# A change to a kernel

A Trainium2 kernel in raw Bass. Each change is traced through the code before it is run; then its result is given, and at the end why.

## The inputs

From the reference program:

~~~python
D_MODEL = 1024
BATCH = 1
SEQ = 1024
DEPTH = 1
DEC_BATCH = 8
DEC_SEQ = 1
PAST_LEN = 8192
PAGE_SIZE = 128
LRU_W = D_MODEL
LRU_HEADS = 16
LRU_BLOCK = LRU_W // LRU_HEADS
LRU_C = 8.0
CONV_W = 4
SSD_INNER = D_MODEL
SSD_HEADS = 16
SSD_HEAD_DIM = SSD_INNER // SSD_HEADS
SSD_GROUPS = 2
SSD_STATE = 128
SSD_CHUNK = 128
SSD_CONV_DIM = SSD_INNER + 2 * SSD_GROUPS * SSD_STATE
MIX_W = LRU_W + SSD_INNER
IN_COLS = 2 * LRU_W + SSD_INNER + SSD_CONV_DIM + SSD_HEADS
SPLITS = (LRU_W, 2 * LRU_W, 2 * LRU_W + SSD_INNER, 2 * LRU_W + SSD_INNER + SSD_CONV_DIM)
N_EXPERT_GROUPS = 4
EXPERTS_PER_GROUP = 8
N_EXPERTS = N_EXPERT_GROUPS * EXPERTS_PER_GROUP
TOP_K = 2
D_FF_EXPERT = D_MODEL // 2
MOE_BLOCK = 128
N_MOD = 6
LN_EPS = 1e-5
RMS_EPS = 1e-6
kernel_name = 'hymba_rglru_ssd_hmoe_step'
~~~

The reference program's inputs, by name, type and shape:

~~~text
x_prompt: float32 [1, 1024, 1024]
x_sample: float32 [8, 1, 1024]
c_prompt: float32 [1, 1024]
c_sample: float32 [8, 1024]
state_lru_conv: float32 [1, 8, 3, 1024]
state_lru_h: float32 [1, 8, 1024]
state_ssd_conv: float32 [1, 8, 3, 1536]
state_ssd: float32 [1, 8, 16, 64, 128]
w_ada: float32 [1, 1024, 6144]
b_ada: float32 [1, 6144]
w_in: float32 [1, 1024, 4624]
lru_conv_w: float32 [1, 4, 1024]
lru_conv_b: float32 [1, 1024]
lru_wa: float32 [1, 16, 64, 64]
lru_ba: float32 [1, 16, 64]
lru_wx: float32 [1, 16, 64, 64]
lru_bx: float32 [1, 16, 64]
lru_lambda: float32 [1, 1024]
lru_norm_g: float32 [1, 1024]
ssd_conv_w: float32 [1, 4, 1536]
ssd_conv_b: float32 [1, 1536]
ssd_dt_bias: float32 [1, 16]
ssd_a_log: float32 [1, 16]
ssd_d: float32 [1, 16]
ssd_norm_g: float32 [1, 1024]
w_out: float32 [1, 2048, 1024]
ln1_g: float32 [1, 1024]
ln1_b: float32 [1, 1024]
w_rg: float32 [1, 1024, 4]
b_rg: float32 [1, 4]
w_re: float32 [1, 1024, 32]
b_re: float32 [1, 32]
w_gate: float32 [1, 32, 1024, 512]
w_up: float32 [1, 32, 1024, 512]
w_down: float32 [1, 32, 512, 1024]
ln2_g: float32 [1, 1024]
ln2_b: float32 [1, 1024]
~~~

## The kernel

This version passes the check below. Parts that the changes do not touch are left out, as marked.

~~~python
from contextlib import ExitStack
import numpy as np
import concourse.bass as bass
from concourse import mybir
F32 = mybir.dt.float32
F32R = mybir.dt.float32r
I32 = mybir.dt.int32
U32 = mybir.dt.uint32
ALU = mybir.AluOpType
ACT = mybir.ActivationFunctionType
AX = mybir.AxisListType
P = 128
D = 1024
KT = D // P
SEQ = 1024
NT = SEQ // P
DEC = 8
CONV = 4
HEADS = 16
HD = 64
# ... lines 21 to 25 left out
NE = 32
NG = 4
EG = NE // NG
FF = 512
CAP = 32
NOV = 64
NMOD = 6
TE = SEQ + DEC * CONV
# ... lines 34 to 39 left out
class Chain:
    def __init__(self, eng, sem, base=0):
        self.eng, self.sem, self.base, self.n = eng, sem, base, 0
    def __call__(self, ins):
        self.n += 1
        ins.then_inc(self.sem, 1)
        self.eng.wait_ge(self.sem, self.base + self.n)
def build_step(nc, x_prompt, x_sample, c_prompt, c_sample, state_lru_conv, state_lru_h, state_ssd_conv,
               state_ssd, w_ada, b_ada, w_in, lru_conv_w, lru_conv_b, lru_wa, lru_ba, lru_wx, lru_bx,
               lru_lambda, lru_norm_g, ssd_conv_w, ssd_conv_b, ssd_dt_bias, ssd_a_log, ssd_d,
               ssd_norm_g, w_out, ln1_g, ln1_b, w_rg, b_rg, w_re, b_re, w_gate, w_up, w_down,
               ln2_g, ln2_b, y_prompt, y_sample, prompt_lru_conv, prompt_lru_h, prompt_ssd_conv,
               prompt_ssd, sample_lru_conv, sample_lru_h, sample_ssd_conv, sample_ssd):
    ctx = ExitStack()
    def sb(name, shape, dt=F32, scope=None):
        return (scope or ctx).enter_context(nc.sbuf_tensor(name, shape, dt))
    def dram(name, shape, dt=F32):
        return nc.dram_tensor(name, shape, dt, kind="Internal").ap()
    with ctx:
        NTT = NT + 1
        NBLK = NE + NOV + 8
        NO_TOKEN = 4096
        QW = P // CAP
        DQ = D // QW
        mod_d = dram("mod_d", [1 + DEC, NMOD * D])
        x_d = dram("x_d", [KT, P, TE])
        z_d = dram("z_d", [KT, P, TE])
        y_d = dram("y_d", [2 * KT, P, SEQ])
        acs_d = dram("acs_d", [NT, HEADS * P])
        bcs_d = dram("bcs_d", [4, DEC * P])
        xp1_d = dram("xp1_d", [SEQ + DEC, D])
        v_d = dram("v_d", [SEQ + DEC, D])
        f_d = dram("f_d", [2 * (SEQ + DEC), D])
# ... lines 73 to 78 left out
        eidx = sb("eidx", [P, NE])
        qidx = sb("qidx", [P, NBLK])
# ... lines 81 to 87 left out
        PS = ctx.enter_context(nc.psum_tensor("PS", [P, 8, 512], F32))
        WORDS, SPLIT = 47640, 23936
        BIG = 2 * KT * TE + 4 * D
        upper_scope = ExitStack()
        upper = sb("upper", [P, WORDS - SPLIT], scope=upper_scope)
        upper_scope.close()
        wo_scope = ExitStack()
        wo_raw = sb("wo_raw", [P, 2 * KT * D], scope=wo_scope)
# ... lines 96 to 102 stand in the diff
        wss = [big[:, 2 * KT * TE + 2048 * b:2 * KT * TE + 2048 * b + 2048].rearrange("p (s k c) -> p s k c", s=2, k=KT)
               for b in range(2)]
        first = ExitStack()
        wdts = sb("wdts", [P, 2, KT, HEADS], F32R, scope=first)
        sb("upper_end", [P, WORDS - SPLIT - BIG - 2 * KT * HEADS], scope=first)
        arena = sb("arena", [P, SPLIT], scope=first)
        exd = sb("exd", [P, KT, 2 * DEC], scope=first)
        Dch = sb("Dch", [P, KT], scope=first)
        def at(off, *dims, parts=P, base=None):
            n = int(np.prod(dims))
            a = base
            if base is None:
                a, off = (arena, off) if off < SPLIT else (upper, off - SPLIT)
            assert off + n <= a.shape[1], (off, dims)
            v = a[0:parts, off:off + n]
            if len(dims) == 2:
                v = v.rearrange("p (a b) -> p a b", a=dims[0])
            if len(dims) == 3:
                v = v.rearrange("p (a b c) -> p a b c", a=dims[0], b=dims[1])
            assert len(dims) < 4
            return v
        PT2 = sb("PT2", [P, XT, 29], scope=first)
        cur2 = [sb(f"cur2{b}", [P, 29], scope=first) for b in range(2)]
        cso = sb("cso", [P, KT + XT, 27], scope=first)
        hso = sb("hso", [P, KT, 9], scope=first)
        ssT = sb("ssT", [P, 2, KT, 9], scope=first)
        spl = sb("spl", [P, KT, 2], scope=first)
        dtr = sb("dtr", [P, 8, NT + 1, HEADS], scope=first)
        DT, DTA, ACS, TOT, CD, DXW = [dtr[:, i, :, :] for i in range(6)]
        wdt = sb("wdt", [P, KT, HEADS], scope=first)
        dtb = sb("dtb", [P, 2, HEADS], scope=first)
        Dh = sb("Dh", [HEADS, 1], scope=first)
        bada4 = sb("bada4", [P, 3, 512], scope=first)
        lnst = sb("lnst", [P, 2, 16], scope=first)
        sm = sb("sm", [P, 8, 24], scope=first)
# ... lines 138 to 144 left out
        xt.append(at(22912, D, parts=DEC))
        cin, cs = [at(1024 * i, D, parts=9) for i in range(2)]
        prow = at(8448, D, parts=42)
        prow2 = at(9472, XBC, parts=29)
# ... lines 149 to 184 left out
        def sem(name):
            s = nc.alloc_semaphore(name)
            in_first.append(s)
            return s
# ... lines 189 to 285 left out
        vector_once = sem("vector_once")
# ... lines 287 to 297 left out
        with nc.Block() as block:
            @block.sync
            def _(sp):
                sp.dma_start(cin[0:1, :], c_prompt).then_inc(c_loaded, 16)
                sp.dma_start(cin[1:9, :], c_sample).then_inc(c_loaded, 16)
                def load_w(col, b):
                    sp.dma_start(wsl[b], win_t[:, :, bass.ds(col, P)]).then_inc(w_loaded[b], 16)
# ... lines 305 to 325 left out
                sp.dma_start(dtb[:, 0, :], ssd_dt_bias[0:1, :].to_broadcast([P, HEADS])).then_inc(small_loaded, 16)
                sp.dma_start(dtb[:, 1, :], ssd_a_log[0:1, :].to_broadcast([P, HEADS])).then_inc(small_loaded, 16)
# ... lines 328 to 394 left out
            def _(gp):
# ... lines 396 to 406 left out
                for g in range(4):
                    gp.dma_start(badaP[32 * g:32 * g + 32, :, :],
                                 b_ada[:, 0:2 * D].rearrange("a (s c i n) -> s i a c n", s=2, c=4, i=2)[g // 2, g % 2]
                                 .to_broadcast([32, 4, P])).then_inc(bada_loaded, 16)
                gp.dma_start(xt[NT], x_sample[:, 0, :]).then_inc(xt_loaded[NT], 16)
                for dst, src in ((prow[0:4, :], lru_conv_w[0]), (prow[4:5, :], lru_conv_b),
# ... lines 413 to 417 left out
                    gp.dma_start(dst, src).then_inc(rows_loaded, 16)
                for dst, src in ((prow2[0:4, :], ssd_conv_w[0]), (prow2[4:5, :], ssd_conv_b),
                                 (prow2[5:29, :], state_ssd_conv[0].rearrange("b k n -> (b k) n"))):
                    gp.dma_start(dst, src).then_inc(rows2_loaded, 16)
# ... lines 422 to 429 left out
                gp.iota(itmp[:, 0:NBLK], pattern=[[1, NBLK]], base=0, channel_multiplier=0).then_inc(gc, 1)
                gp.iota(tokid, pattern=[[QW * P, NTT]], base=0, channel_multiplier=QW).then_inc(gc, 1)
# ... lines 432 to 434 left out
                step(gp.affine_select(out=tokv[:, :], in_=tokv[:, :], compare_op=ALU.is_ge, fill=0.0,
                                      base=SEQ + DEC - 1, pattern=[[-P, NTT]], channel_multiplier=-1))
                step(gp.tensor_copy(tokS[:, 0, :], tokv[:, :]))
                step(gp.tensor_scalar(tokS[:, 1, :], tokv[:, :], float(QW * (SEQ + DEC)), None, ALU.add))
                step(gp.affine_select(out=tokS[:, 1, :], in_=tokS[:, 1, :], compare_op=ALU.is_ge, fill=0.0,
                                      base=SEQ + DEC - 1, pattern=[[-P, NTT]], channel_multiplier=-1))
                gp.tensor_scalar(desc[:, :], itmp[:, 0:EG], -1.0, float(EG), ALU.mult, ALU.add).then_inc(gpsimd_once, 1)
                gp.tensor_copy(eidx[:, :], itmp[:, 0:NE]).then_inc(gpsimd_once, 1)
                gp.tensor_copy(qidx[:, :], itmp[:, :]).then_inc(gpsimd_once, 1)
                gp.wait_ge(vector_once, CT_READY)
                gp.memset(uT[:, :, SEQ:TE], 0.0).then_inc(gpsimd_once, 1)
# ... lines 446 to 448 left out
                with gp.Fori(0, 4) as i:
                    for b in range(2):
# ... lines 451 to 454 left out
                        gp.sem_inc(pool_gate, 1)
# ... lines 456 to 472 left out
                gp.dma_start(xS, x_d[:, :, SEQ:TE].rearrange("k p t -> p k t")).then_inc(xS_loaded, 16)
# ... lines 474 to 508 left out
                gp.dma_start(zS, z_d[:, :, SEQ:TE].rearrange("k p t -> p k t")).then_inc(zS_loaded, 16)
# ... lines 510 to 521 left out
                for j in range(NT):
# ... lines 523 to 526 left out
                    gp.dma_start(y_d[j], yl[:, 0:SEQ]).then_inc(yl_stored, 16)
# ... lines 528 to 532 left out
            def _(act):
# ... lines 534 to 554 left out
                def conv_tile(b, r, t):
# ... lines 556 to 566 left out
                    act.activation(cso[:, bass.ds(t + KT, 1), 0:3].rearrange("p a k -> p (a k)"),
                                   xb2[b][:, SEQ:SEQ + 3], ACT.Copy).then_inc(al, 1)
# ... lines 569 to 639 left out
                for j in range(NT):
# ... lines 641 to 660 left out
                    act.activation(cso[:, j, 0:3], xbl[:, SEQ:SEQ + 3], ACT.Copy).then_inc(al, 1)
# ... lines 662 to 701 left out
            def _(pe):
# ... lines 703 to 850 left out
                for j in range(NT):
# ... lines 852 to 878 left out
                    for h in range(HEADS):
# ... lines 880 to 882 left out
                        dst = PS[q:q + HD, 6 + k // 4, P * (k % 4):P * (k % 4) + P]
# ... lines 884 to 907 left out
            def _(ve):
# ... lines 909 to 1063 left out
                def s_step(k):
# ... lines 1065 to 1074 left out
                    ve.tensor_reduce(yr[:, k, :], t2t, AX.X, ALU.add).then_inc(yr_ready, 1)
# ... lines 1076 to 1119 left out
                def mask_products(j):
                    ve.wait_ge(cb_mm, j + 1)
                    ve.tensor_tensor(CBm, PS[:, 6, 0:2 * P].rearrange("p (g l) -> p g l", g=2),
                                     tri[:, :].unsqueeze(1).to_broadcast([P, 2, P]), ALU.mult).then_inc(cbm_ready, 1)
                st = Chain(ve, vl, 36)
                for j in range(NT):
# ... lines 1126 to 1144 left out
                    for g in range(2):
                        ve.tensor_tensor(SEG[:, 8 * g:8 * g + 8, :], SEG[:, 8 * g:8 * g + 8, :],
                                         CBm[:, g:g + 1, :].to_broadcast([P, 8, P]), ALU.mult).then_inc(m_ready, 1)
                    for g in range(2):
                        ve.tensor_tensor(ER[:, 8 * g:8 * g + 8, :], ER[:, 8 * g:8 * g + 8, :],
                                         BC[:, 2 + g:3 + g, j * P:(j + 1) * P].to_broadcast([P, 8, P]),
# ... lines 1151 to 1190 left out
                    st(ve.tensor_copy(hso[:, j, 0:1], thr[:, SEQ - 1:SEQ]))
# ... lines 1192 to 1195 left out
                    ve.tensor_copy(yS[:, j, :], yl[:, S0:TE:CONV]).then_inc(ys_copied, 1)
                    if j + 1 < NT:
                        w_low(1, 11 + j, wraw[1])
                ve.wait_ge(ys_copied, NT)
# ... lines 1200 to 1208 stand in the diff
        sel = sb("sel", [P, 2, DEC])
        wr = sb("wr", [P, KT, 36])
        brb = sb("brb", [P, 36])
        Lg = sb("Lg", [P, NTT, 36])
        gat = sb("gat", [P, 2, NTT])
# ... lines 1214 to 1222 stand in the diff
        mv2 = [sb(f"mv2{b}", [P, 2]) for b in range(2)]
# ... lines 1224 to 1231 stand in the diff
            return at(off, *dims, base=t)
        WH = [split(low, 2048 + D * i, D) for i in range(2 * KT)]
        WL = [split(big, D * i, D) for i in range(2 * KT)]
        wraw_o = [at(D * i, D, base=wo_raw) for i in range(2 * KT)]
# ... lines 1236 to 1240 left out
        rowint = at4(4480, P).bitcast(I32)
        V, vT, O = at2(0, D), at2(1024, KT, P), at2(2048, D)
        R0 = 3072
        gate1, ln1g, ln1b, sc2, sh2 = [at2(R0 + 1024 * i, D) for i in range(5)]
        X = [at2(8192 + 1024 * b, D) for b in range(2)]
        ysq = at2(10240, KT, P)
        dpart = at4(3584, 512)
        ysD4 = at2(11264, 2, 2, 32)
        ysDq = at2(11392, 2 * KT, DEC)
        gtmp = [at2(R0 + 2048 + NE * NTT * i, NTT, NE) for i in range(7)]
        gon = at(10240, 4 * NTT, EG, base=arena2).rearrange("p (a t) e -> p a t e", a=4)
        cnt = at2(10528, 6, NE)
# ... lines 1253 to 1275 stand in the diff
        gc = sem("gpsimd_step")
        icur_ready = sem("icur_ready")
        eT_mm = sem("eT_mm")
        xT_ready = sem("xT_ready")
# ... lines 1280 to 1286 left out
        rows2n_loaded = sem("rows2n_loaded")
# ... lines 1288 to 1290 left out
        fin_ready = sem("fin_ready")
        fstat_ready = sem("fstat_ready")
        fvar_ready = sem("fvar_ready")
        fstd_ready = sem("fstd_ready")
# ... lines 1295 to 1302 stand in the diff
        gu_mm = sem("gu_mm")
        down_mm = sem("down_mm")
        xg_loaded = [sem(f"xg_loaded{b}") for b in range(2)]
        yo_stored = [sem(f"yo_stored{b}") for b in range(2)]
        f_loaded = [sem(f"f_loaded{s}") for s in range(RING)]
        xf_loaded = [sem(f"xf_loaded{t}") for t in range(NTT)]
# ... lines 1309 to 1325 left out
        pa_mm = sem("pa_mm")
# ... lines 1327 to 1343 left out
        xp1_stored = [sem(f"xp1_stored{b}") for b in range(2)]
# ... lines 1345 to 1348 left out
        (RANK_MM, TOKT_MM, CTL_MM, TOKS_MM) = \
            (1, 2, 3, 4)
        vector_once = sem("vector_once")
        (RSEL_READY, A_READY, RANK_READY, APART_READY, UNIT_READY, IDX_READY, CTL_READY, IDXS_READY) = \
            (2, 4, 5, 6, 7, 8, 9, 10)
        scalar_once = sem("scalar_once")
        (REXP_READY,) = \
# ... lines 1356 to 1362 stand in the diff
        ORDER = [0, 1, 2, 3, NT, 4, 5, 6, 7]
        POS = {t: q for q, t in enumerate(ORDER)}
        QD = POS[NT]
        def rows_of(q):
# ... lines 1367 to 1369 left out
        def half_done(eng, h):
            eng.wait_ge(pb_mm if h % 2 else pa_mm, POS[h // 2] + 1)
        with nc.Block() as block:
            @block.sync
            def _(sp):
# ... lines 1375 to 1380 left out
                def load_x(q):
                    if q >= 2:
                        sp.wait_ge(v_ready, q - 1)
                        sp.wait_ge(xp1_stored[q % 2], 16 * (q // 2))
                    if q == QD:
                        sp.dma_start(X[q % 2][0:DEC, :], x_sample[:, 0, :]).then_inc(xr_loaded[q % 2], 16)
                    else:
                        sp.dma_start(X[q % 2], x_prompt[0, first_row(q):first_row(q) + P, :]).then_inc(xr_loaded[q % 2], 16)
# ... lines 1389 to 1395 left out
                for dst, src in ((gate1, mod_d[0:1, 2 * D:3 * D]), (ln1g, ln1_g), (ln1b, ln1_b),
                                 (sc2, mod_d[0:1, 4 * D:5 * D]), (sh2, mod_d[0:1, 3 * D:4 * D])):
                    sp.dma_start(dst, src.to_broadcast([P, D])).then_inc(rows1_loaded, 16)
                    if dst is gate1:
                        load_x(0)
                load_x(1)
                for dst, src in ((wr[:, :, 0:NG], w_rg[0]), (wr[:, :, NG:NG + NE], w_re[0])):
                    sp.dma_start(dst, src.rearrange("(k p) n -> p k n", p=P)).then_inc(wr_loaded, 16)
                sp.dma_start(brb[:, 0:NG], b_rg.to_broadcast([P, NG])).then_inc(wr_loaded, 16)
                sp.dma_start(brb[:, NG:NG + NE], b_re.to_broadcast([P, NE])).then_inc(wr_loaded, 16)
                for q in range(NTT - 1):
                    if q + 1 != QD:
                        for h in (2 * ORDER[q + 1], 2 * ORDER[q + 1] + 1):
                            if h >= 3:
                                load_half(h)
# ... lines 1411 to 1460 stand in the diff
                    for a in range(2):
                        row = a * (SEQ + DEC) + t * P
                        sp.dma_start(f12[t % RING][a][0:rows, :], f_d[row:row + rows, :])\
                            .then_inc(f_loaded[t % RING], 16)
                for b in range(2):
                    sp.wait_ge(yo_stored[b], pairs * 16 + 16)
                for t in range(RING):
                    load_f(t, P)
                for t in range(NTT):
                    if t + RING < NTT:
                        sp.wait_ge(fin_ready, t + 1)
                        load_f(t + RING, P if t + RING < NT else DEC)
                    if t > 0:
                        sp.wait_ge(y_ready, t)
                        sp.dma_start(y_prompt[0, (t - 1) * P:t * P, :], xf[t - 1]).then_inc(y_stored, 16)
                sp.wait_ge(y_ready, NTT)
                sp.dma_start(y_sample[:, 0, :], xf[NT][0:DEC, :]).then_inc(y_stored, 16)
# ... lines 1478 to 1480 left out
            def _(gp):
                step = Chain(gp, gc)
                step(gp.iota(rowint, pattern=[[0, QW], [1, CAP]], base=0, channel_multiplier=0))
                step(gp.tensor_copy(rowidx[:, :], rowint))
                step(gp.iota(lane_int[:, 0:1], pattern=[[1, 1]], base=0, channel_multiplier=1))
# ... lines 1486 to 1493 stand in the diff
                gp.tensor_tensor(sel[:, :, :], ident[:, 0:64].rearrange("p (n r) -> p n r", n=2)[:, :, 0:DEC],
                                 ident[:, 64:128].rearrange("p (n r) -> p n r", n=2)[:, :, 0:DEC], ALU.add).then_inc(sel_made, 1)
                for q in range(NTT):
                    r = rows_of(q)
                    gp.wait_ge(xp1_ready, q + 1)
                    gp.dma_start(xp1_d[first_row(q):first_row(q) + r, :], X[q % 2][0:r, :]).then_inc(xp1_stored[q % 2], 16)
                    if q == QD - 1:
                        gp.dma_start(O[0:DEC, :], mod_d[1:9, 2 * D:3 * D]).then_inc(drow_loaded, 16)
                    if q == QD:
                        gp.dma_start(O[0:DEC, :], mod_d[1:9, 3 * D:4 * D]).then_inc(drow_loaded, 16)
                    gp.wait_ge(v_ready, q + 1)
                    gp.dma_start(v_d[first_row(q):first_row(q) + r, :], V[0:r, :]).then_inc(v_stored, 16)
                    if q == QD - 1:
# ... lines 1507 to 1512 stand in the diff
                for a in range(2):
                    gp.affine_select(out=gtmp[a], in_=gtmp[a], compare_op=ALU.is_ge, fill=0.0, base=SEQ + DEC - 1,
                                     pattern=[[-P, NTT], [0, NE]], channel_multiplier=-1).then_inc(gpsimd_once, 1)
                gp.wait_ge(vector_once, APART_READY)
                gp.tensor_tensor(inblk, inblk, tokS[:, :, :].rearrange("p a t -> p (a t)").unsqueeze(2)
                                 .to_broadcast([P, 2 * NTT, NBLK]), ALU.mult).then_inc(gpsimd_once, 1)
# ... lines 1519 to 1521 left out
                v_q = v_d.rearrange("t (q n) -> (t q) n", q=QW)
                f_q = f_d.rearrange("t (q n) -> (t q) n", q=QW)
                def gather(u, b):
                    gp.wait_ge(icur_ready, u + 1)
                    gp.sem_inc(pool_gate, 1)
                    gp.indirect_dma_start(xg[b], None, v_q, bass.IndirectOffsetOnAxis(ap=icur[b][:, :], axis=0),
                                          bounds_check=QW * (SEQ + DEC) - 1, oob_is_err=False)\
                        .then_inc(xg_loaded[b], 16)
                def scatter(u, b):
                    gp.wait_ge(yo_ready, u + 1)
                    gp.wait_ge(scur_ready, u + 1)
                    gp.sem_inc(pool_gate, 1)
                    gp.indirect_dma_start(f_q, bass.IndirectOffsetOnAxis(ap=scur[b][:, :], axis=0), yo[b], None,
                                          bounds_check=QW * 2 * (SEQ + DEC) - 1, oob_is_err=False)\
# ... lines 1536 to 1538 left out
                gp.wait_ge(vector_once, IDXS_READY)
                pairs = gp.value_load(ctl[0:1, CTL_N:CTL_N + 1], min_val=NE // 2 - 1, max_val=(NE + NOV) // 2 - 1)
# ... lines 1541 to 1550 left out
            def _(act):
# ... lines 1552 to 1571 left out
                def pa_out(q):
                    act.wait_ge(pa_mm, q + 1)
# ... lines 1574 to 1650 left out
                def hb_out(u):
                    act.wait_ge(gu_mm, u * QW + QW)
                    act.wait_ge(hT_mm, u)
                    act.activation(hb, PS[:, 3, 0:FH], ACT.Copy).then_inc(hb_ready, 1)
                def half_tanh(u):
                    act.wait_ge(hT_mm, u + 1)
                    act.wait_ge(h1_ready, u)
                    act.activation(hth, half[:, :, 0, :], ACT.Tanh, scale=0.5).then_inc(hth_ready, 1)
                def y_out(u, j, b):
                    act.wait_ge(down_mm, u + 1)
                    act.wait_ge(yo_stored[b], j * 16)
                    act.activation(yo[b], PS[:, 6, 0:DQ], ACT.Copy).then_inc(yo_ready, 1)
                def gate_copy(u, before):
# ... lines 1664 to 1671 stand in the diff
                                           ACT.Copy).then_inc(gate_copied, 1)
                    with act.If(new < 1):
# ... lines 1674 to 1680 stand in the diff
                for u in range(2):
                    half_tanh(u)
                    gate_copy(u + 2, u + 1)
                    hb_out(u + 1)
# ... lines 1685 to 1695 left out
                def diagonals(t):
                    for a in range(2):
                        act.activation(dg[t % RING][a], ident[:, :], ACT.Copy, scale=gat[:, a, t:t + 1])\
                            .then_inc(diag_ready, 1)
                for t in range(RING):
                    diagonals(t)
                y_out(pairs * 2 + 1, pairs, 1)
                for t in range(NTT):
# ... lines 1704 to 1707 left out
                    if t + RING < NTT:
                        act.wait_ge(fsum_mm, t + 1)
                        diagonals(t + RING)
            @block.tensor
            def _(pe):
# ... lines 1713 to 1755 left out
                def out_tile(q):
                    t = ORDER[q]
                    for half in range(2):
# ... lines 1759 to 1770 left out
                        mm.then_inc(pb_mm if half else pa_mm, 1)
                def out_decode(q):
# ... lines 1773 to 1783 left out
                    mm.then_inc(pa_mm, 1)
# ... lines 1785 to 1804 left out
                pe.matmul(PS[:, 0, 0:NE * NTT], tri[:, :], A, start=True, stop=True)
                pe.matmul(PS[:, 1, 0:NE * NTT], ones[:, :], A, start=True, stop=True).then_inc(tensor_once, 1)
                pe.wait_ge(vector_once, APART_READY)
                for n in range(2 * NTT):
# ... lines 1809 to 1815 stand in the diff
                for n in range(2 * NTT):
                    mm = pe.matmul(PS[:, 7, 0:NBLK], inrow[:, n, :], inblk[:, n, :], start=(n == 0), stop=(n == 2 * NTT - 1))
                mm.then_inc(tensor_once, 1)
                def x_turn(u, j, b):
                    pe.wait_ge(xg_loaded[b], j * 16 + 16)
                    pe.wait_ge(xT_ready, u)
                    for c in range(2):
                        mm = pe.transpose(PS[:, 0, P * c:P * c + P], xg[b][:, c::2], ident[:, :])
                    mm.then_inc(eT_mm, 1)
                def gate_up(u):
                    pe.wait_ge(xT_ready, u + 1)
                    pe.wait_ge(hb_ready, u)
                    for q in range(QW):
                        pe.wait_ge(gate_copied, u * QW + (q + 1))
                        pe.wait_ge(up_copied, u * QW + (q + 1))
                        for c in range(2):
                            for g in range(4):
                                w = 4096 * (g // 2) + 1024 * q + 512 * c + FH * (g % 2)
                                mm = pe.matmul(PS[32 * g:32 * g + 32, 3, 0:FH], xT[:, c, CAP * q:CAP * q + CAP],
                                               wcur[:, w:w + FH], start=(q == 0 and c == 0),
                                               stop=(q == QW - 1 and c == 1))
                        mm.then_inc(gu_mm, 1)
                def h_turn(u):
                    pe.wait_ge(hb_ready, u + 1)
                    pe.wait_ge(hT_ready, u)
                    for c in range(2):
                        mm = pe.transpose(PS[:, 4, P * c:P * c + P], hb[:, P * c:P * c + P], ident[:, :])
                    mm.then_inc(hT_mm, 1)
                def down(u):
                    pe.wait_ge(hT_ready, u + 1)
                    pe.wait_ge(down_copied, u + 1)
                    pe.wait_ge(yo_ready, u)
                    for c in range(FF // P):
                        for g in range(4):
                            mm = pe.matmul(PS[32 * g:32 * g + 32, 6, 0:DQ], hT[:, c % 2, CAP * (c // 2):CAP * (c // 2) + CAP],
                                           wcur[:, 8192 + 1024 * c + DQ * g:8192 + 1024 * c + DQ * g + DQ],
                                           start=(c == 0), stop=(c == FF // P - 1))
                    mm.then_inc(down_mm, 1)
                pe.wait_ge(vector_once, CTL_READY)
                pairs = pe.value_load(ctl[0:1, CTL_N:CTL_N + 1], min_val=NE // 2 - 1, max_val=(NE + NOV) // 2 - 1)
# ... lines 1856 to 1875 left out
                def f_sum(t, rows):
                    s = t % RING
                    pe.wait_ge(diag_ready, 2 * t + 2)
                    pe.wait_ge(f_loaded[s], 32 * (t // RING + 1))
                    if t >= RING:
                        pe.wait_ge(fsum_read, t - RING + 1)
# ... lines 1882 to 1890 left out
            def _(ve):
# ... lines 1892 to 1983 left out
                for q in range(1, NTT):
# ... lines 1985 to 1995 left out
                    if q == 1:
                        ve.wait_ge(ysdq_ready, 1)
                        for s in range(2):
                            ve.tensor_reduce(ysD4[:, 1 - s, 0, 0:DEC], ysDq[:, s * KT:(s + 1) * KT, :]
                                             .rearrange("p k t -> p t k"), AX.X, ALU.add).then_inc(row.sem, 1)
# ... lines 2001 to 2033 left out
                for a, oh in enumerate((o1, o2h)):
                    ve.tensor_tensor(gtmp[a].rearrange("p t (g e) -> p t g e", g=NG),
                                     ohg.unsqueeze(3).to_broadcast([P, NTT, NG, EG]),
                                     oh.unsqueeze(2).to_broadcast([P, NTT, NG, EG]), ALU.mult).then_inc(vector_once, 1)
# ... lines 2038 to 2046 left out
                tot, rank, off = gtmp[2], gtmp[3], gtmp[4]
                ovm = at2(R0 + 2048 + NE * NTT * 4, 2 * NTT, NE)
                both = at2(R0 + 2048, 2 * NTT, NE)
                step(ve.tensor_copy(tot, PS[:, 1, 0:NE * NTT].rearrange("p (t e) -> p t e", e=NE)))
                step(ve.memset(off[:, 0, :], 0.0))
                for t in range(NT):
                    step(ve.tensor_tensor(off[:, t + 1, :], off[:, t, :], tot[:, t, :], ALU.add))
                n_e, nov, bend, bstart, onesE, spare = [cnt[:, i, :] for i in range(6)]
                step(ve.tensor_tensor(n_e, off[:, NT, :], tot[:, NT, :], ALU.add))
                step(ve.tensor_tensor(rank, off, PS[:, 0, 0:NE * NTT].rearrange("p (t e) -> p t e", e=NE), ALU.add))
                ROUND = 1.5 * 2.0 ** 23 * CAP
                step(ve.tensor_scalar(n_e, n_e, 1.0, -1.0 - (CAP - 1) / 2, ALU.max, ALU.add))
                step(ve.tensor_scalar(n_e, n_e, ROUND, None, ALU.add))
                step(ve.tensor_scalar(nov, n_e, -ROUND, None, ALU.add))
                step(ve.memset(onesE, 1.0))
                step(ve.tensor_tensor_scan(bend, onesE, nov, 0.0, ALU.mult, ALU.add))
                step(ve.scalar_tensor_tensor(out=bend, in0=eidx[:, :], scalar=float(CAP), in1=bend,
                                             op0=ALU.mult, op1=ALU.add))
                step(ve.tensor_tensor(bstart, bend, nov, ALU.subtract))
                step(ve.tensor_tensor(rank, bstart.unsqueeze(1).to_broadcast([P, NTT, NE]), rank, ALU.add))
                step(ve.tensor_tensor(ovm.rearrange("p (a t) e -> p a t e", a=2), both.rearrange("p (a t) e -> p a t e", a=2),
                                      rank.unsqueeze(1).to_broadcast([P, 2, NTT, NE]), ALU.mult))
                step(ve.tensor_reduce(gsm[:, 8:10, :].rearrange("p a t -> p (a t)"), ovm, AX.X, ALU.add))
# ... lines 2070 to 2072 left out
                step(ve.tensor_scalar(start_of, places, -(CAP - 1) / 2, ROUND, ALU.add, ALU.add))
                step(ve.tensor_scalar(start_of, start_of, -ROUND, None, ALU.add))
                step(ve.tensor_tensor(row_of, places, start_of, ALU.subtract))
                ve.wait_ge(xp1_stored[0], 16 * 5)
                ve.wait_ge(xp1_stored[1], 16 * 4)
                ve.wait_ge(v_stored, 16 * NTT)
                step(ve.scalar_tensor_tensor(out=inblk, in0=qidx[:, :].unsqueeze(1).to_broadcast([P, 2 * NTT, NBLK]),
                                             scalar=float(CAP), in1=start_of.unsqueeze(2).to_broadcast([P, 2 * NTT, NBLK]),
                                             op0=ALU.mult, op1=ALU.is_equal))
                step(ve.tensor_tensor(intok.rearrange("p (a t) q -> p a t q", a=2),
                                      inblk.rearrange("p (a t) q -> p a t q", a=2), tokv[:, :].unsqueeze(1).unsqueeze(3).to_broadcast([P, 2, NTT, NBLK]),
                                      ALU.mult))
                ve.wait_ge(gpsimd_once, ROWIDX_MADE)
                ve.tensor_tensor(inrow, rowidx[:, :].unsqueeze(1).to_broadcast([P, 2 * NTT, P]),
                                 row_of.unsqueeze(2).to_broadcast([P, 2 * NTT, P]), ALU.is_equal).then_inc(vector_once, 1)
                step(ve.tensor_scalar(bend, bend, 1.0 / CAP, 1.0, ALU.mult, ALU.add))
                step(ve.tensor_scalar(n_e[:, 0:1], bend[:, NE - 1:NE], 0.5, -0.75, ALU.mult, ALU.add))
                step(ve.tensor_scalar(n_e[:, 0:1], n_e[:, 0:1], ROUND / CAP, None, ALU.add))
                step(ve.tensor_scalar(ctl[0:1, CTL_N:CTL_N + 1], n_e[0:1, 0:1], -ROUND / CAP, None, ALU.add))
                step(ve.tensor_scalar(bend[:, NE - 1:NE], bend[:, NE - 1:NE], float(NBLK), None, ALU.add))
# ... lines 2093 to 2098 stand in the diff
                ve.tensor_tensor(unit_of[:, 0:1], unit_of[:, 1:2], unit_of[:, 0:1], ALU.subtract).then_inc(vector_once, 1)
                ve.wait_ge(tensor_once, TOKT_MM)
                ve.tensor_scalar(idxT[:, :], PS[:, 2, 0:NBLK], lane[:, 1:2], None, ALU.add).then_inc(vector_once, 1)
                ve.wait_ge(vector_once, IDX_READY)
                for u in range(2):
                    ve.tensor_copy(icur[u][:, :], idxT[:, u:u + 1]).then_inc(icur_ready, 1)
                step(ve.tensor_scalar(ctl[0:1, CTL_E:CTL_G], bend[0:1, :], 1.0, None, ALU.add))
                step(ve.tensor_scalar(ctl[0:1, CTL_G:CTL_N], bend[0:1, :], float(QW), float(QW), ALU.mult, ALU.add))
# ... lines 2107 to 2113 stand in the diff
                    ve.wait_ge(gu_mm, u * QW)
                    ve.tensor_copy(xT, PS[:, 0, 0:2 * P].rearrange("p (c t) -> p c t", c=2)).then_inc(xT_ready, 1)
                def h_out(u):
                    ve.wait_ge(hth_ready, u + 1)
                    ve.scalar_tensor_tensor(out=h1, in0=hth, scalar=1.0, in1=half[:, :, 0, :], op0=ALU.add, op1=ALU.mult)\
# ... lines 2119 to 2121 left out
                    ve.scalar_tensor_tensor(out=hT, in0=h1, scalar=0.5, in1=half[:, :, 1, :], op0=ALU.mult, op1=ALU.mult)\
                        .then_inc(hT_ready, 1)
                def gather_rows(u, b):
                    ve.tensor_copy(icur[b][:, :], idxT[:, bass.ds(u, 1)]).then_inc(icur_ready, 1)
                def scatter_rows(u, j, b):
                    ve.wait_ge(yo_stored[b], j * 16)
# ... lines 2128 to 2142 stand in the diff
                                           ring[:, bass.ds(w + (4096 + 1024 * q), 1024)]).then_inc(up_copied, 1)
                    with ve.If(new < 1):
                        ve.sem_inc(up_copied, QW)
# ... lines 2146 to 2158 stand in the diff
                ve.wait_ge(tensor_once, TOKS_MM)
                ve.tensor_scalar(idxS[:, :], PS[:, 7, 0:NBLK], lane[:, 1:2], None, ALU.add).then_inc(vector_once, 1)
                up_copy(1, 0)
                x_out(1)
                gather_rows(3, 1)
                ve.wait_ge(vector_once, IDXS_READY)
# ... lines 2165 to 2171 left out
                ve.wait_ge(vector_once, CTL_READY)
                pairs = ve.value_load(ctl[0:1, CTL_N:CTL_N + 1], min_val=NE // 2 - 1, max_val=(NE + NOV) // 2 - 1)
# ... lines 2174 to 2186 left out
                ve.wait_ge(rows2n_loaded, 48)
                def combine(t, rows):
                    q, s, d = slice(0, rows), t % RING, t % 2
                    part = f12[s][0][q, :]
                    x = xf[t][q, :]
                    ve.wait_ge(fsum_mm, t + 1)
                    ve.tensor_tensor(part.rearrange("p (a n) -> p a n", a=2), PS[q, 2 * s:2 * s + 2, :],
                                     (gate2 if t < NT else gate2d)[q, :].rearrange("p (a n) -> p a n", a=2),
                                     ALU.mult).then_inc(fsum_read, 1)
                    ve.wait_ge(fsum_read, t + 1)
                    ve.wait_ge(xf_loaded[t], 16)
# ... lines 2198 to 2204 left out
                def finish(t, rows):
                    q, d = slice(0, rows), t % 2
                    x = xf[t][q, :]
# ... lines 2208 to 2250 left out
~~~

## The check

Each version is built for the chip and then run in the instruction-level simulator with its race detector on. The run must end, and the outputs must be finite and agree with the reference within bounds. A version can fail by a data race, a semaphore race, a deadlock, NaN or inf, wrong values, a read of memory that it has not written, or a refusal by the build. The simulator fills memory that was never written with NaN and refuses most reads of bytes that still belong to an earlier tile.

## Change 1, to the kernel above

~~~diff
--- before.py
+++ after.py
@@ -96,7 +96,7 @@
         big_end = sb("big_end", [P, BIG - 2 * KT * D], scope=wo_scope)
         wo_scope.close()
         ring_scope = ExitStack()
-        ring = sb("ring", [P, 9 * KT * FF], scope=ring_scope)
+        ring = sb("ring", [P, 11 * KT * FF], scope=ring_scope)
         ring_scope.close()
         big = sb("big", [P, BIG], F32R)
         us = big[:, 0:2 * KT * TE].rearrange("p (s k t) -> p s k t", s=2, k=KT)
@@ -1200,9 +1200,6 @@
         nc.clear_and_free_semaphores(in_first)
         nc.all_engine_barrier()
         first.close()
-        lower_scope = ExitStack()
-        lower = sb("lower", [P, 18432], scope=lower_scope)
-        lower_scope.close()
         low = sb("low", [P, 18432], F32R)
         arena2 = sb("arena2", [P, 11520])
         rs = [sb(f"rs{b}", [P, 2]) for b in range(2)]
@@ -1214,9 +1211,10 @@
         gsm = sb("gsm", [P, 12, NTT])
         rowidx = sb("rowidx", [P, P])
         slot_step = sb("slot_step", [P, NE])
+        down_step = sb("down_step", [P, NE])
         lane = sb("lane", [P, 2])
         lane_int = sb("lane_int", [P, 2], I32)
-        unit_of = sb("unit_of", [P, 3])
+        unit_of = sb("unit_of", [P, 4])
         icur = [sb(f"icur{b}", [P, 1], I32) for b in range(2)]
         scur = [sb(f"scur{b}", [P, 1], I32) for b in range(2)]
         st2 = [sb(f"st2{b}", [P, 12]) for b in range(2)]
@@ -1224,8 +1222,6 @@
         sd2 = [sb(f"sd2{b}", [P, 2]) for b in range(2)]
         def at2(off, *dims, parts=P):
             return at(off, *dims, parts=parts, base=arena2)
-        def at3(off, *dims, parts=P):
-            return at(off, *dims, parts=parts, base=lower)
         def at4(off, *dims, parts=P):
             return at(off, *dims, parts=parts, base=big_end)
         def split(t, off, *dims):
@@ -1253,23 +1249,25 @@
         inrow = at2(0, 2 * NTT, P)
         intok = at2(R0, 2 * NTT, NBLK)
         inblk = at2(7168, 2 * NTT, NBLK)
-        SLOTS, SLOT = 2, 3 * KT * FF
-        R1 = (SLOTS + 1) * SLOT - BIG
-        wcur = ring[:, 0:SLOT]
-        xg = [at3(R1 + DQ * b, DQ) for b in range(2)]
-        yo = [at3(R1 + 512 + DQ * b, DQ) for b in range(2)]
+        GU, DN = 2 * KT * FF, KT * FF
+        GU_AT, DN_AT = [12288, 20480, 36864], [28672, 32768]
+        wcur = ring[:, 0:GU + DN]
         FH = FF // 2
-        hb, xT = at3(R1 + 1024, FH), at2(11264, 2, P)
-        hT, hth, h1 = [at3(R1 + 1280 + 128 * i, 2, 2 * CAP) for i in range(3)]
-        idxT, idxS = [at3(R1 + 1664 + NBLK * i, NBLK).bitcast(I32) for i in range(2)]
-        ctl = at3(R1 + 1664 + 2 * NBLK, 3 * NBLK + 2 * NE + 1).bitcast(I32)
-        gate2, ln2g, ln2b = [at2(7168 + D * i, D) for i in range(3)]
+        hb = at2(5632, FH)
+        hT, hth, h1 = [at2(5888 + 128 * i, 2, 2 * CAP) for i in range(3)]
+        yo = [at2(6272 + DQ * b, DQ) for b in range(2)]
+        xT = at2(6784, 2, P)
+        xg = [at2(9040 + DQ * b, DQ) for b in range(2)]
+        idxT, idxS = [at2(9552 + NBLK * i, NBLK).bitcast(I32) for i in range(2)]
+        ctl = at2(9552 + 2 * NBLK, 4 * NBLK + 2 * NE + 1).bitcast(I32)
+        def at5(off, *dims, parts=P):
+            return at(off, *dims, parts=parts, base=ring)
         RING = 4
-        H0 = R1 - SLOT
-        f12 = [[at3(H0 + 2048 * s + 1024 * a, D) for a in range(2)] for s in range(RING)]
-        xf = [at2(D * i, D) for i in range(7)] + [at3(H0 + 8192 + D * i, D) for i in range(2)]
-        gate2d = at3(H0 + 10240, D)
-        dg = [[at3(H0 + 11264 + 256 * s + 128 * a, P) for a in range(2)] for s in range(RING)]
+        xf = [at2(7040, D), at2(10496, D)] + [at5(GU_AT[1] + D * i, D) for i in range(7)]
+        gate2 = at5(GU_AT[1] + 7 * D, D)
+        ln2g, ln2b, gate2d = [at5(DN_AT[1] + D * i, D) for i in range(3)]
+        dg = [[at5(DN_AT[1] + 3 * D + 256 * s + 128 * a, P) for a in range(2)] for s in range(RING)]
+        f12 = [[at5(GU_AT[2] + 2048 * s + 1024 * a, D) for a in range(2)] for s in range(RING)]
         def sem(name):
             return ctx.enter_context(nc.semaphore("late_" + name))
         pool_gate = sem("pool_gate")
@@ -1295,8 +1293,10 @@
         frec_ready = sem("frec_ready")
         fc_ready = sem("fc_ready")
         y_ready = sem("y_ready")
-        we_loaded = [sem(f"we_loaded{s}") for s in range(SLOTS + 1)]
-        we_here = sem("we_here")
+        gu_loaded = [sem(f"gu_loaded{s}") for s in range(4)]
+        dn_loaded = [sem(f"dn_loaded{s}") for s in range(3)]
+        gu_here = sem("gu_here")
+        dn_here = sem("dn_here")
         gate_copied = sem("gate_copied")
         up_copied = sem("up_copied")
         down_copied = sem("down_copied")
@@ -1356,7 +1356,7 @@
             (2,)
         gpsimd_once = sem("gpsimd_once")
         ROWIDX_MADE, XG_ZEROED, AM_READY, PLACES_READY = 1, 2, 4, 5
-        CTL_E = 3 * NBLK
+        CTL_E = 4 * NBLK
         CTL_G = CTL_E + NE
         CTL_N = CTL_G + NE
         SSD, LRU = 1, 0
@@ -1411,50 +1411,56 @@
                     if q + 1 >= 2:
                         load_x(q + 1)
                 def load_gate_up(x):
-                    s = SLOTS - x % SLOTS if x else 0
+                    s, w = ((x - 1) % 3, GU_AT[(x - 1) % 3]) if x else (3, 0)
                     for i, src in enumerate((w_gate, w_up)):
-                        sp.dma_start(ring[:, SLOT * s + 4096 * i:SLOT * s + 4096 * i + 4096]
-                                     .rearrange("p (q f) -> p q f", q=QW),
-                                     src[0, x].rearrange("(q p c) f -> p q (c f)", q=QW, p=P)).then_inc(we_loaded[s], 16)
+                        sp.dma_start(ring[:, w + 4096 * i:w + 4096 * i + 4096].rearrange("p (q f) -> p q f", q=QW),
+                                     src[0, x].rearrange("(q p c) f -> p q (c f)", q=QW, p=P)).then_inc(gu_loaded[s], 16)
                 def load_down(x):
-                    s = SLOTS - x % SLOTS if x else 0
-                    sp.dma_start(ring[:, SLOT * s + 8192:SLOT * s + 12288].rearrange("p (c n) -> p c n", c=FF // P),
-                                 w_down[0, x].rearrange("(c p) n -> p c n", p=P)).then_inc(we_loaded[s], 16)
+                    s, w = ((x - 1) % 2, DN_AT[(x - 1) % 2]) if x else (2, GU)
+                    sp.dma_start(ring[:, w:w + DN].rearrange("p (c n) -> p c n", c=FF // P),
+                                 w_down[0, x].rearrange("(c p) n -> p c n", p=P)).then_inc(dn_loaded[s], 16)
                 def copied_down(x):
                     return sp.value_load(ctl[0:1, CTL_E + x - 1:CTL_E + x], min_val=2, max_val=NBLK)
                 def copied_gate_up(x):
                     return sp.value_load(ctl[0:1, CTL_G + x - 1:CTL_G + x], min_val=2 * QW, max_val=QW * NBLK)
+                sp.wait_ge(pa_mm, NTT)
+                load_gate_up(0)
                 sp.wait_ge(pb_mm, NTT)
-                for x in range(SLOTS + 1):
+                load_down(0)
+                for x in (1, 2):
                     load_gate_up(x)
                     load_down(x)
-                sp.wait_ge(vector_once, CTL_READY)
+                sp.wait_ge(vector_once, IDXS_READY)
+                sp.wait_ge(tensor_once, TOKS_MM)
+                for b, n in ((0, 5), (1, 4)):
+                    sp.wait_ge(xp1_stored[b], 16 * n)
+                load_gate_up(3)
+                for t in range(2):
+                    sp.dma_start(xf[t], xp1_d[t * P:(t + 1) * P, :]).then_inc(xf_loaded[t], 16)
                 for x in range(NE):
-                    sp.wait_ge(we_loaded[SLOTS - x % SLOTS if x else 0], 48 * ((x + 1) // SLOTS if x else 1))
-                    sp.sem_inc(we_here, 1)
+                    sp.wait_ge(gu_loaded[(x - 1) % 3 if x else 3], 32 * ((x + 2) // 3 if x else 1))
+                    sp.sem_inc(gu_here, 1)
                     if x >= 2 and x + 1 < NE:
                         sp.wait_ge(down_copied, copied_down(x - 1))
                         load_down(x + 1)
-                    if x >= 1 and x + 2 < NE:
+                    sp.wait_ge(dn_loaded[(x - 1) % 2 if x else 2], 16 * ((x + 1) // 2 if x else 1))
+                    sp.sem_inc(dn_here, 1)
+                    if x >= 1 and x + 3 < NE:
                         chunks = copied_gate_up(x)
                         sp.wait_ge(gate_copied, chunks)
                         sp.wait_ge(up_copied, chunks)
-                        load_gate_up(x + 2)
-                    if x == NE - 2:
-                        sp.wait_ge(vector_once, IDXS_READY)
-                        sp.wait_ge(tensor_once, TOKS_MM)
-                        for b, n in ((0, 5), (1, 4)):
-                            sp.wait_ge(xp1_stored[b], 16 * n)
-                        for t in range(7):
+                        load_gate_up(x + 3)
+                    if x == NE - 3:
+                        chunks = copied_gate_up(x)
+                        sp.wait_ge(gate_copied, chunks)
+                        sp.wait_ge(up_copied, chunks)
+                        for t in range(2, NT):
                             sp.dma_start(xf[t], xp1_d[t * P:(t + 1) * P, :]).then_inc(xf_loaded[t], 16)
-                        for dst, src in ((gate2, mod_d[0:1, 5 * D:6 * D]), (ln2g, ln2_g), (ln2b, ln2_b)):
-                            sp.dma_start(dst, src.to_broadcast([P, D])).then_inc(rows2n_loaded, 16)
-                units, chunks = copied_down(NE - 2), copied_gate_up(NE - 2)
-                sp.wait_ge(gate_copied, chunks)
-                sp.wait_ge(up_copied, chunks)
-                sp.wait_ge(down_copied, units)
-                sp.dma_start(xf[7], xp1_d[7 * P:8 * P, :]).then_inc(xf_loaded[7], 16)
-                sp.dma_start(xf[NT][0:DEC, :], xp1_d[SEQ:SEQ + DEC, :]).then_inc(xf_loaded[NT], 16)
+                        sp.dma_start(gate2, mod_d[0:1, 5 * D:6 * D].to_broadcast([P, D])).then_inc(rows2n_loaded, 16)
+                        sp.dma_start(xf[NT][0:DEC, :], xp1_d[SEQ:SEQ + DEC, :]).then_inc(xf_loaded[NT], 16)
+                sp.wait_ge(down_copied, copied_down(NE - 2))
+                for dst, src in ((ln2g, ln2_g), (ln2b, ln2_b)):
+                    sp.dma_start(dst, src.to_broadcast([P, D])).then_inc(rows2n_loaded, 16)
                 sp.dma_start(gate2d[0:DEC, :], mod_d[1:9, 5 * D:6 * D]).then_inc(gate2d_loaded, 16)
                 pairs = sp.value_load(ctl[0:1, CTL_N:CTL_N + 1], min_val=NE // 2 - 1, max_val=(NE + NOV) // 2 - 1)
                 def load_f(t, rows):
@@ -1486,8 +1492,10 @@
                 step(gp.memset(lane[:, 1:2], float(QW * NO_TOKEN)))
                 for i in range(1, QW):
                     step(gp.memset(lane[CAP * i:CAP * i + CAP, 1:2], float(QW * NO_TOKEN + i)))
-                step(gp.memset(slot_step[:, :], float(SLOT)))
-                step(gp.memset(slot_step[:, 0::2], -float(SLOT)))
+                for e in range(3):
+                    step(gp.memset(slot_step[:, e::3], float(GU_AT[e % 3] - GU_AT[(e + 2) % 3])))
+                for e in range(2):
+                    step(gp.memset(down_step[:, e::2], float(DN_AT[e % 2] - DN_AT[(e + 1) % 2])))
                 gp.tensor_copy(lane[:, 0:1], lane_int[:, 0:1]).then_inc(gpsimd_once, 1)
                 gp.memset(ySs, 0.0).then_inc(ysd_zeroed, 1)
                 gp.memset(ysD4, 0.0).then_inc(ysd_zeroed, 1)
@@ -1507,6 +1515,8 @@
                         gp.wait_ge(v_stored, 16 * QD)
                         gp.wait_ge(vt_mm, QD)
                         gp.dma_start(V[0:DEC, :], mod_d[1:9, 4 * D:5 * D]).then_inc(drow_loaded, 16)
+                gp.wait_ge(xp1_stored[0], 16 * 5)
+                gp.wait_ge(xp1_stored[1], 16 * 4)
                 step(gp.memset(xg[0], 0.0))
                 gp.memset(xg[1], 0.0).then_inc(gpsimd_once, 1)
                 gp.wait_ge(vector_once, A_READY)
@@ -1664,8 +1674,8 @@
                     new = act.value_load(ctl[0:1, bass.ds(u, 1)], min_val=0, max_val=1)
                     with act.If(new > 0):
                         here = act.value_load(ctl[0:1, bass.ds(u + NBLK, 1)], min_val=1, max_val=NE)
-                        w = act.value_load(ctl[0:1, bass.ds(u + 2 * NBLK, 1)], min_val=SLOT, max_val=SLOT * SLOTS)
-                        act.wait_ge(we_here, here)
+                        w = act.value_load(ctl[0:1, bass.ds(u + 2 * NBLK, 1)], min_val=GU_AT[0], max_val=GU_AT[2])
+                        act.wait_ge(gu_here, here)
                         for q in range(QW):
                             act.wait_ge(gu_mm, before * QW + (q + 1))
                             act.activation(wcur[:, 1024 * q:1024 * q + 1024], ring[:, bass.ds(w + 1024 * q, 1024)],
@@ -1674,7 +1684,7 @@
                         act.sem_inc(gate_copied, QW)
                 act.wait_ge(vector_once, CTL_READY)
                 pairs = act.value_load(ctl[0:1, CTL_N:CTL_N + 1], min_val=NE // 2 - 1, max_val=(NE + NOV) // 2 - 1)
-                act.wait_ge(we_here, 1)
+                act.wait_ge(gu_here, 1)
                 act.sem_inc(gate_copied, QW)
                 gate_copy(1, 0)
                 hb_out(0)
@@ -1809,7 +1819,7 @@
                     mm = pe.matmul(PS[:, 2, 0:NBLK], inrow[:, n, :], intok[:, n, :], start=(n == 0), stop=(n == 2 * NTT - 1))
                 mm.then_inc(tensor_once, 1)
                 pe.wait_ge(vector_once, UNIT_READY)
-                for i in range(3):
+                for i in range(4):
                     mm = pe.matmul(PS[0:1, 5, P * i:P * i + P], unit_of[:, i:i + 1], ident[:, :], start=True, stop=True)
                 mm.then_inc(tensor_once, 1)
                 pe.wait_ge(gpsimd_once, PLACES_READY)
@@ -2093,6 +2103,8 @@
                 step(ve.tensor_scalar(spare, bend, lane[:, 0:1], None, ALU.is_le))
                 step(ve.tensor_tensor(n_e, spare, slot_step[:, :], ALU.mult))
                 step(ve.tensor_reduce(unit_of[:, 2:3], n_e, AX.X, ALU.add))
+                step(ve.tensor_tensor(n_e, spare, down_step[:, :], ALU.mult))
+                step(ve.tensor_reduce(unit_of[:, 3:4], n_e, AX.X, ALU.add))
                 step(ve.tensor_reduce(unit_of[:, 1:2], spare, AX.X, ALU.add))
                 step(ve.tensor_scalar(spare, bend, lane[:, 0:1], None, ALU.is_lt))
                 step(ve.tensor_reduce(unit_of[:, 0:1], spare, AX.X, ALU.add))
@@ -2107,7 +2119,9 @@
                 ve.wait_ge(tensor_once, CTL_MM)
                 step(ve.tensor_copy(ctl[0:1, 0:NBLK], PS[0:1, 5, 0:NBLK]))
                 step(ve.tensor_scalar(ctl[0:1, NBLK:2 * NBLK], PS[0:1, 5, P:P + NBLK], 1.0, None, ALU.add))
-                ve.tensor_scalar(ctl[0:1, 2 * NBLK:3 * NBLK], PS[0:1, 5, 2 * P:2 * P + NBLK], float(2 * SLOT), None, ALU.add)                    .then_inc(vector_once, 1)
+                step(ve.tensor_scalar(ctl[0:1, 2 * NBLK:3 * NBLK], PS[0:1, 5, 2 * P:2 * P + NBLK], float(GU_AT[2]), None, ALU.add))
+                ve.tensor_scalar(ctl[0:1, 3 * NBLK:4 * NBLK], PS[0:1, 5, 3 * P:3 * P + NBLK], float(DN_AT[1]), None, ALU.add)\
+                    .then_inc(vector_once, 1)
                 half = PS[:, 4, 0:2 * P].rearrange("p (c m r) -> p c m r", c=2, m=2)
                 def x_out(u):
                     ve.wait_ge(eT_mm, u + 1)
@@ -2128,15 +2142,12 @@
                     ve.tensor_copy(scur[b][:, :], idxS[:, bass.ds(u, 1)]).then_inc(scur_ready, 1)
                 def new_unit(u):
                     return ve.value_load(ctl[0:1, bass.ds(u, 1)], min_val=0, max_val=1)
-                def slot_of(u):
-                    here = ve.value_load(ctl[0:1, bass.ds(u + NBLK, 1)], min_val=1, max_val=NE)
-                    w = ve.value_load(ctl[0:1, bass.ds(u + 2 * NBLK, 1)], min_val=SLOT, max_val=SLOT * SLOTS)
-                    ve.wait_ge(we_here, here)
-                    return w
                 def up_copy(u, before):
                     new = new_unit(u)
                     with ve.If(new > 0):
-                        w = slot_of(u)
+                        here = ve.value_load(ctl[0:1, bass.ds(u + NBLK, 1)], min_val=1, max_val=NE)
+                        w = ve.value_load(ctl[0:1, bass.ds(u + 2 * NBLK, 1)], min_val=GU_AT[0], max_val=GU_AT[2])
+                        ve.wait_ge(gu_here, here)
                         for q in range(QW):
                             ve.wait_ge(gu_mm, before * QW + (q + 1))
                             ve.tensor_copy(wcur[:, 4096 + 1024 * q:5120 + 1024 * q],
@@ -2146,13 +2157,16 @@
                 def down_copy(u):
                     new = new_unit(u)
                     with ve.If(new > 0):
-                        w = slot_of(u)
+                        here = ve.value_load(ctl[0:1, bass.ds(u + NBLK, 1)], min_val=1, max_val=NE)
+                        w = ve.value_load(ctl[0:1, bass.ds(u + 3 * NBLK, 1)], min_val=DN_AT[0], max_val=DN_AT[1])
+                        ve.wait_ge(dn_here, here)
                         ve.wait_ge(down_mm, u)
-                        ve.tensor_copy(wcur[:, 8192:12288], ring[:, bass.ds(w + 8192, 4096)]).then_inc(down_copied, 1)
+                        ve.tensor_copy(wcur[:, GU:GU + DN], ring[:, bass.ds(w, DN)]).then_inc(down_copied, 1)
                     with ve.If(new < 1):
                         ve.sem_inc(down_copied, 1)
-                ve.wait_ge(we_here, 1)
+                ve.wait_ge(gu_here, 1)
                 ve.sem_inc(up_copied, QW)
+                ve.wait_ge(dn_here, 1)
                 ve.sem_inc(down_copied, 1)
                 x_out(0)
                 gather_rows(2, 0)
~~~

### Trace

1. Hunks in order.
- `ring` grows from 9 to 11 × 4096 words, 36864 to 45056.
- The `lower` alias goes, and `at3` with it.
- `down_step` is new; `unit_of` gains a fourth column.
- The layout changes. Gate/up and down slots become separate: `GU_AT = [12288, 20480, 36864]`, `DN_AT = [28672, 32768]`. `hb`, `hT`, `hth`, `h1`, `yo`, `xT`, `xg`, `idxT`, `idxS`, `ctl` move into `arena2`. `xf`, `gate2`, `f12`, `dg` and others move into `ring` and `arena2`.
- `we_loaded` and `we_here` become `gu_loaded[4]`, `dn_loaded[3]`, `gu_here`, `dn_here`.
- `CTL_E` becomes `4 * NBLK`.
- The sync queue's expert loads, its waits before the expert loop and its final loads are rewritten.
- GpSimd fills `slot_step` and `down_step`, and waits on `xp1_stored` before clearing `xg`.
- ScalarE `gate_copy` uses `gu_here`; TensorE transposes four columns of `unit_of` into bank 5.
- VectorE makes the fourth column and the fourth `ctl` row; `up_copy` and `down_copy` use the new semaphores.

2. Space for `ring`. `TE` = 1024 + 32 = 1056, so `BIG` = 16 × 1056 + 4096 = 20992 words. After `big`, the first scope holds 256 (`wdts`) + 2456 (`upper_end`) + 23936 (`arena`), which makes 47640 words with `big`. A `ring` of 45056 words starts where `big` starts and fits under that already allocated extent. It closes.

3. What does the longer `ring` overlie? `low` is at ring words 20992 to 39424, and `arena2` starts at 39424. Slot `GU_AT[2]`, 36864 to 45056, therefore covers the end of `low` and `arena2[0:5632]`. In that part lie `inrow` (0 to 2304), `intok` (3072 to 4944) and `gtmp[0]` with part of `gtmp[1]`. The first write there is `load_gate_up(3)`, after `sp.wait_ge(vector_once, IDXS_READY)` and `sp.wait_ge(tensor_once, TOKS_MM)`. The last matmul that reads `inrow` increments to `TOKS_MM`, so those printed reads precede it.

4. New places in `arena2`:
- `hb` 5632–5888, `hT/hth/h1` 5888–6272, `yo` 6272–6784, `xT` 6784–7040.
- `xg` 9040–9552, `idxT/idxS` 9552–9760, `ctl` 9760–10241.
- `xf[0]` 7040–8064, `xf[1]` 10496–11520.

`inblk` is 18 × 104 = 1872 words from 7168 and ends at 9040, just below `xg`. `xg` lies in `X[0]` and `X[1]`; the added `gp.wait_ge(xp1_stored[0], 16 * 5)` and `gp.wait_ge(xp1_stored[1], 16 * 4)` precede its clearing. The last word of `ctl`, `CTL_N` = 416 + 64 = 480, falls on `arena2[10240]`, the first word of `gon`. The last uses of `gon` are partly left out, so that word is neither cleared nor charged.

5. Slot arithmetic. The word for expert x is `GU_AT[2]` plus the sum of `slot_step[e]` for e < x.
- For x = 1: 36864 + (12288 − 36864) = 12288.
- For x = 2: plus 20480 − 12288, giving 20480.
- For x = 3: plus 36864 − 20480, giving 36864.

These match `GU_AT[(x - 1) % 3]`. For down, x = 1 gives 32768 + (28672 − 32768) = 28672 and x = 2 gives 32768, matching `DN_AT[(x - 1) % 2]`. The fourth transpose writes bank 5 columns 384 to 511, inside one 2 KiB bank. `down_step` is finished before the `gpsimd_once` increment that VectorE awaits as `ROWIDX_MADE`.

6. Load counts. For x = 1 the wait is `gu_loaded[0]` ≥ 32 × (3 // 3) = 32, which is two DMAs of 16. For x = 4 it is 64 on the same semaphore. For x = 2, `dn_loaded[1]` ≥ 16; for x = 3, `dn_loaded[0]` ≥ 32. For x = 0, slot 3 needs 32 and slot 2 of `dn_loaded` needs 16. The counts agree.

7. Start of the weight loads. `sp.wait_ge(pa_mm, NTT)` now precedes `load_gate_up(0)` into ring words 0 to 8192, which are `WL[0]` to `WL[7]`. Could TensorE still read these for the last tile's second half? Which `WL` entries each `half` reads is in left-out lines of `out_tile`, so this stays undecided and carries no verdict.

8. Order on the sync queue before the expert loop. After the loads of experts 0, 1 and 2 come
`sp.wait_ge(vector_once, IDXS_READY)` and `sp.wait_ge(tensor_once, TOKS_MM)`, then the loop, whose first trip issues `sp.sem_inc(gu_here, 1)` and `sp.sem_inc(dn_here, 1)`. The earlier version waited only for `CTL_READY` here and left `IDXS_READY` until x = `NE - 2`. `IDXS_READY` is 10. Who makes the tenth increment, and does it depend on `gu_here`?

9. The last VectorE increments of `vector_once`:
- `inrow`: 6 (`APART_READY`).
- the subtract into `unit_of[:, 0:1]`: 7.
- `idxT`: 8 (`IDX_READY`).
- the new last row of `ctl`: 9 (`CTL_READY`).
- `idxS`: 10.

So 10 comes only from `ve.tensor_scalar(idxS[:, :], PS[:, 7, 0:NBLK], ...)`.

10. What stands in front of `idxS` on VectorE? After the definitions, the straight-line code is `ve.wait_ge(gu_here, 1)`, `ve.sem_inc(up_copied, QW)`, `ve.wait_ge(dn_here, 1)`, `ve.sem_inc(down_copied, 1)`, `x_out(0)`, `gather_rows(2, 0)`, `ve.wait_ge(tensor_once, TOKS_MM)`, then `idxS`. The hunk ends at `gather_rows(2, 0)` and the next printed line is the `TOKS_MM` wait, so nothing is hidden between them. VectorE has its own single in-order stream and stops at the first wait with `vector_once` = 9.

11. Could another increment release it? `gu_here` and `dn_here` are new names, so left-out unchanged lines cannot increment them. The diff increments each in one place only, inside `for x in range(NE)` on sync. Sync reaches that loop only when `vector_once` is 10. VectorE makes it 10 only after `gu_here` is 1. With `gu_here` = 0 and `vector_once` = 9 neither engine can move. No data value or schedule alters this, since both waits are unconditional.

12. The other engines follow. ScalarE stops at `act.wait_ge(gu_here, 1)`. TensorE may issue `x_turn(0)`, but `gate_up(0)` needs `xT_ready` from `x_out(0)`, which sits behind VectorE's stopped wait. `TOKS_MM` itself can be reached, but it does not free sync.

13. Later code, briefly. In the loop, `load_gate_up(x + 3)` waits for the copies of expert x out of the same slot, and the `xf[2]` onward loads into `GU_AT[1]` at x = 29 wait for expert 29, whose slot is (28 % 3) = 1. These guards fit, but the loop is never entered.

14. Ranking. The word shared by `ctl` and `gon` and the early `pa_mm` load are only open questions. The cycle between sync's `IDXS_READY` wait and VectorE's `gu_here` wait holds on every schedule. The forecast is that the run stops with `vector_once` at 9 and `gu_here` at 0, a deadlock.

Verdict before the run: it deadlocks (chance of passing: 3 in 100).

### Result

The version deadlocked.

~~~text
DeadlockException: Deadlock detected!
simulate(): machine quiescent with 5 timeline(s) still parked — deadlock:
  Core 0: DVE waits for SP, SP waits for DVE.
  The program has branches, so an instruction said to be still to come may never run.
  Core 0: DVE is stuck at I-10511 (EventSemaphore, just before kernel.py:2129): late_gu_here (Sem135) is 0 and must be >= 1. SP I-6264 (EventSemaphore, just after kernel.py:1439) would add 1, but comes 6 instructions after I-6257, where SP is stuck; 31 more instructions would add to it.
  Core 0: SP is stuck at I-6257 (EventSemaphore, just before kernel.py:1416): late_vector_once (Sem203) is 9 and must be >= 10. DVE I-10519 (TensorScalarPtr, kernel.py:2174) would add 1, but comes 5 instructions after I-10511, where DVE is stuck.
  Core 0: PL is stuck at I-7259 (EventSemaphore, just before kernel.py:1537): late_icur_ready (Sem107) is 2 and must be >= 3. DVE I-10517 (TensorCopy, kernel.py:2139) would add 1, but comes 4 instructions after I-10511, where DVE is stuck; 5 more instructions would add to it.
  Core 0: ACT is stuck at I-7627 (EventSemaphore, just before kernel.py:1674): late_gu_here (Sem135) is 0 and must be >= 1. SP I-6264 (EventSemaphore, just after kernel.py:1439) would add 1, but comes 6 instructions after I-6257, where SP is stuck; 31 more instructions would add to it.
  ... the rest is left out
~~~

## Trying a fix

Steps 8 to 11 found it: `late_vector_once` 9 of 10 is SP's `IDXS_READY` wait before the loop; `late_gu_here` 0 of 1 is DVE's wait before `idxS`. Expert 0 must be announced before that wait, so the guarded block moves behind trip 0's two increments.

~~~diff
--- before.py
+++ after.py
@@ -1431,11 +1431,4 @@
                     load_gate_up(x)
                     load_down(x)
-                sp.wait_ge(vector_once, IDXS_READY)
-                sp.wait_ge(tensor_once, TOKS_MM)
-                for b, n in ((0, 5), (1, 4)):
-                    sp.wait_ge(xp1_stored[b], 16 * n)
-                load_gate_up(3)
-                for t in range(2):
-                    sp.dma_start(xf[t], xp1_d[t * P:(t + 1) * P, :]).then_inc(xf_loaded[t], 16)
                 for x in range(NE):
                     sp.wait_ge(gu_loaded[(x - 1) % 3 if x else 3], 32 * ((x + 2) // 3 if x else 1))
@@ -1446,4 +1439,12 @@
                     sp.wait_ge(dn_loaded[(x - 1) % 2 if x else 2], 16 * ((x + 1) // 2 if x else 1))
                     sp.sem_inc(dn_here, 1)
+                    if x == 0:
+                        sp.wait_ge(vector_once, IDXS_READY)
+                        sp.wait_ge(tensor_once, TOKS_MM)
+                        for b, n in ((0, 5), (1, 4)):
+                            sp.wait_ge(xp1_stored[b], 16 * n)
+                        load_gate_up(3)
+                        for t in range(2):
+                            sp.dma_start(xf[t], xp1_d[t * P:(t + 1) * P, :]).then_inc(xf_loaded[t], 16)
                     if x >= 1 and x + 3 < NE:
                         chunks = copied_gate_up(x)
~~~

VectorE needs only the first `gu_here` and `dn_here` increments, `x_out(0)` and `TOKS_MM` to reach `idxS`, so sync's wait can end. `load_gate_up(3)` keeps every guard and still precedes `load_gate_up(4)`; the load counts stand. Open risks are the early `pa_mm` load, the `ctl` and `gon` overlap, and reuse of `arena2` in left-out lines. These printed guards fit, so passing is likelier than not. Chance of passing: 80 in 100.

The patched version passed the check.

The run confirms that moving the guarded block breaks the cycle; no chip ran the patched version. It is a cure and keeps every load and guard, but `load_gate_up(3)` now also waits for expert 0's loads. "Expert 0 must be announced before that wait" is too strong: by the printed lines, moving VectorE's `TOKS_MM` wait and `idxS` write ahead of its `gu_here` wait would break the cycle too, which was not tried.

## Why change 1 failed

A wait can end only if some engine can reach the increment that it counts without first needing something that stands behind the wait. This follows from each engine's in-order instruction stream.

Between the loads of the first experts and the loop, the original kernel waited only for `CTL_READY`; it incremented `we_here` from x = 0, and took the `IDXS_READY` wait at `x == NE - 2`.

A chip would hang too (not run): both waits are unconditional in the code, and the Trainium skill's debugging page names an unsatisfiable set of semaphore waits as a cause of hangs.

The trace in hindsight. The forecast of a deadlock was right, and steps 8 to 11 decided it. One statement is false: step 1 lists `xT` among the tiles that move into `arena2`, but it was already there, at word 11264, and only moves to 6784; the forecast does not rest on it. The counts hold on recount: `arena2[0:5632]` under slot `GU_AT[2]`, `ctl` ending at 10241, `CTL_N` = 480, slot words 12288, 20480, 36864.

Steps 4 and 7 rested on left-out lines and left two doubts open: the word shared by `ctl` and `gon`, and the load of expert 0's gate and up weights after `pa_mm` alone. The patched version keeps both arrangements and passes, so neither is a fault the check sees; that says nothing about a chip.

To carry over. When a wait is moved ahead of a loop that increments a semaphore, find the instruction that satisfies the wait and read every earlier wait on its engine, and on the engines that those waits depend on, for one that only the loop can meet.
